# A change to a kernel

A Trainium2 kernel in Tile for eight cores. Each change is traced through the code before it is run; then its result is given, and at the end why.

## The inputs

From the reference program:

~~~python
D_MODEL = 2048
BATCH = 1
SEQ = 256
DEPTH = 1
CHUNK = 64
N_META = 16
CONV_WIDTH = D_MODEL // 2
CONV_GROUPS = 8
CONV_KERNEL = 31
HEAD_DIM = 128
N_DELTA_HEADS = (D_MODEL // 2) // HEAD_DIM
DELTA_WIDTH = N_DELTA_HEADS * HEAD_DIM
SHORT_CONV = 4
MIX_WIDTH = CONV_WIDTH + DELTA_WIDTH
N_GROUPS = 4
EXPERTS_PER_GROUP = 8
N_EXPERTS = N_GROUPS * EXPERTS_PER_GROUP
TOP_K = 2
D_EXPERT = 512
EPS = 1e-6
IN_COLS = 2 * CONV_WIDTH + 4 * DELTA_WIDTH + 2 * N_DELTA_HEADS
kernel_name = 'hybrid_conformer_deltanet_hmoe'
_drawn_inputs = setup_float32
def setup_float32(seed: int = 0) -> dict:
    key = jax.random.key(0)
    ks = jax.random.split(key, 24)
    f32 = jnp.float32
    def nrm(k, shape, scale):
        return jax.random.normal(k, shape, f32) * scale
    dt = jnp.exp(jax.random.uniform(ks[9], (DEPTH, N_DELTA_HEADS), f32, math.log(1e-3), math.log(1e-1)))
    return {
        'x': nrm(ks[0], (BATCH, SEQ, D_MODEL), 1.0),
        'meta': nrm(ks[1], (N_META, D_MODEL), 1.0),
        'attn_norm': 1.0 + nrm(ks[2], (DEPTH, D_MODEL), 0.02),
        'w_in': nrm(ks[3], (DEPTH, D_MODEL, IN_COLS), D_MODEL ** -0.5),
        'conv_dw_w': nrm(ks[4], (DEPTH, CONV_KERNEL, CONV_WIDTH), CONV_KERNEL ** -0.5),
        'conv_dw_b': nrm(ks[5], (DEPTH, CONV_WIDTH), 0.02),
        'conv_ln_g': 1.0 + nrm(ks[6], (DEPTH, CONV_WIDTH), 0.02),
        'conv_ln_b': nrm(ks[7], (DEPTH, CONV_WIDTH), 0.02),
        'short_conv_w': nrm(ks[8], (DEPTH, SHORT_CONV, 3 * DELTA_WIDTH), SHORT_CONV ** -0.5),
        'a_log': jnp.log(jax.random.uniform(ks[10], (DEPTH, N_DELTA_HEADS), f32, 1.0, 16.0)),
        'dt_bias': dt + jnp.log(-jnp.expm1(-dt)),
        'delta_norm_g': 1.0 + nrm(ks[11], (DEPTH, HEAD_DIM), 0.02),
        'w_out': nrm(ks[12], (DEPTH, MIX_WIDTH, D_MODEL), MIX_WIDTH ** -0.5),
        'ffn_norm': 1.0 + nrm(ks[13], (DEPTH, D_MODEL), 0.02),
        'w_group': nrm(ks[14], (DEPTH, D_MODEL, N_GROUPS), D_MODEL ** -0.5),
        'b_group': nrm(ks[15], (DEPTH, N_GROUPS), 0.01),
        'w_router': nrm(ks[16], (DEPTH, D_MODEL, N_EXPERTS), D_MODEL ** -0.5),
        'b_router': nrm(ks[17], (DEPTH, N_EXPERTS), 0.01),
        'w_gate': nrm(ks[18], (DEPTH, N_EXPERTS, D_MODEL, D_EXPERT), D_MODEL ** -0.5),
        'w_up': nrm(ks[19], (DEPTH, N_EXPERTS, D_MODEL, D_EXPERT), D_MODEL ** -0.5),
        'w_down': nrm(ks[20], (DEPTH, N_EXPERTS, D_EXPERT, D_MODEL), D_EXPERT ** -0.5),
        'final_norm': 1.0 + nrm(ks[21], (D_MODEL,), 0.02),
    }
def setup_float32(seed=0):
    import zlib
    import numpy as np
    out = dict(_drawn_inputs(seed))
    spreads = {}
    factors = {'attn_norm': 3.403,
     'conv_ln_g': 12.531,
     'conv_ln_b': 24.536,
     'delta_norm_g': 3.714,
     'ffn_norm': 2.875,
     'b_group': 177.141,
     'b_router': 5.294,
     'final_norm': 21.144,
     'conv_dw_b': 3.368}
    for name, (base, spread) in spreads.items():
        noise = np.random.default_rng([zlib.crc32(name.encode()), seed]).standard_normal(out[name].shape)
        drawn = base * np.exp(spread * noise) if base else spread * noise
        out[name] = jnp.asarray(drawn.astype(out[name].dtype))
    for name, factor in factors.items():
        out[name] = (out[name] * factor).astype(out[name].dtype)
    return out
def setup_inputs():
    return {k: jnp.asarray(v).astype(jnp.bfloat16) for k, v in setup_float32(0).items()}
~~~

## The kernel

This version passes the check below. Parts that the changes do not touch are left out, as marked.

~~~python
import numpy as np
import ml_dtypes
from concourse import mybir
import concourse.bass as bass
F32 = mybir.dt.float32
F16 = mybir.dt.float16
BF16 = mybir.dt.bfloat16
I32 = mybir.dt.int32
U32 = mybir.dt.uint32
ACT = mybir.ActivationFunctionType
ALU = mybir.AluOpType
AX = mybir.AxisListType
ALL8 = [list(range(8))]
# ... lines 14 to 20 stand in the diff
    return {
        "conv_dw_w": (None, None, S8),
        "conv_dw_b": (None, S8),
        "conv_ln_g": (None, S8),
        "conv_ln_b": (None, S8),
        "w_router": (None, S8, None),
        "w_group": (None, S8, None),
        "a_log": (None, S8),
        "dt_bias": (None, S8),
        "w_out": (None, None, S8),
    }
def kernel(tc, ins, outs):
    nc = tc.nc
    v, s, g, pe, sy = nc.vector, nc.scalar, nc.gpsimd, nc.tensor, nc.sync
    out = outs[0]
    pid_sp = nc.sync.partition_id()
    pid_act = nc.scalar.partition_id()
    pid_dve = nc.vector.partition_id()
    def bc(ap, shape):
        return ap.broadcast_to(shape)
    ptab = nc.inline_tensor((1.0 * np.arange(8)).astype(np.float32).reshape(8, 1), name="pidtab")
    cst = tc.alloc_tile_pool(name="cst", bufs=1)
    wpool = tc.alloc_tile_pool(name="wpool", bufs=7)
    late = tc.alloc_tile_pool(name="late", bufs=1)
    ptp = tc.alloc_tile_pool(name="ptp", bufs=2, space=bass.MemoryType.PSUM)
    pmm = tc.alloc_tile_pool(name="pmm", bufs=4, space=bass.MemoryType.PSUM)
    pbk = tc.alloc_tile_pool(name="pbk", bufs=2, space=bass.MemoryType.PSUM)
    mx = tc.alloc_tile_pool(name="mx", bufs=1)
    def ps(shape, dt=F32, name="mm"):
        return pmm.tile(shape, dt, tag="mm", name=name)
    def pst_(shape, dt=F32, name="tp"):
        return ptp.tile(shape, dt, tag="tp", name=name)
# ... lines 53 to 68 left out
    R_FN, R_CW, R_CB, R_LG, R_LB, R_NG, R_FS = 28, 44, 75, 76, 77, 78, 79
    NV = 81
# ... lines 71 to 75 left out
    sy.dma_start(out=xm, in_=ins["meta"][:, :])
    s.dma_start(out=vecA[:, :], in_=ins["attn_norm"][0].rearrange("(j p) -> j p", p=128))
    for q in range(3):
        s.dma_start(out=vecS[4 * q:4 * q + 4, :],
                    in_=ins["short_conv_w"][0, :, bass.ds(pid_act * 128 + 1024 * q, 128)])
    sy.dma_start(out=xt[:, 0, :], in_=ins["x"][0, 0:128, :])
    sy.dma_start(out=xt[:, 1, :], in_=ins["x"][0, 128:256, :])
    wbd = mx.tile([128, 16, 16], BF16, name="wbd")
    with nc.allow_non_contiguous_dma(reason="gate columns"):
        sy.dma_start(out=wbd[:], in_=ins["w_in"][0, :, 6144:6160].rearrange("(j p) c -> p j c", p=128))
    adt = cst.tile([128, 2], BF16, name="adt")
    GA, GB, Q, K, V, Z = range(6)
    def load_seg(sg):
        sy.dma_start(out=win[sg],
                     in_=ins["w_in"][0, :, bass.ds(pid_sp * 128 + 1024 * sg, 128)].rearrange("(j p) c -> p j c", p=128))
# ... lines 91 to 94 left out
    sy.dma_start(out=vecB[16:47, :], in_=ins["conv_dw_w"][0])
    sy.dma_start(out=vecB[47:48, :], in_=ins["conv_dw_b"][:, :])
    sy.dma_start(out=vecB[48:49, :], in_=ins["conv_ln_g"][:, :])
    sy.dma_start(out=vecB[49:50, :], in_=ins["conv_ln_b"][:, :])
    sy.dma_start(out=vecB[50:51, :], in_=ins["delta_norm_g"][:, :])
    sy.dma_start(out=vecB[0:16, :], in_=ins["ffn_norm"][0].rearrange("(j p) -> j p", p=128))
    sy.dma_start(out=vecB[51:53, :],
                 in_=ins["ffn_norm"][0, bass.ds(pid_sp * 256, 256)].rearrange("(j p) -> j p", p=128))
# ... lines 103 to 105 left out
    sy.dma_start(out=pidf[:], in_=ptab[bass.ds(pid_sp, 1), 0].partition_broadcast(128))
    wo = late.tile([128, 16, 256], BF16, tag="b8a", name="wo")
    wor = ins["w_out"][0].rearrange("(k p) d -> p k d", p=128)
    sy.dma_start(out=wo[:, 8:16, :], in_=wor[:, 8:16, :])
    sy.dma_start(out=wo[:, 0:8, :], in_=wor[:, 0:8, :])
    xres = late.tile([128, 2, 256], BF16, name="xres")
    sy.dma_start(out=xres[:], in_=ins["x"][0, :, bass.ds(pid_sp * 256, 256)].rearrange("(b p) d -> p b d", p=128))
    wrb = late.tile([128, 2, 36], BF16, name="wrb")
    sy.dma_start(out=wrb[:, :, 0:4], in_=ins["w_group"][0].rearrange("(j p) c -> p j c", p=128))
    sy.dma_start(out=wrb[:, :, 4:36], in_=ins["w_router"][0].rearrange("(j p) c -> p j c", p=128))
    biasb = late.tile([128, 36], BF16, name="biasb")
    sy.dma_start(out=biasb[:, 0:4], in_=ins["b_group"][0].partition_broadcast(128))
    sy.dma_start(out=biasb[:, 4:36], in_=ins["b_router"][0].partition_broadcast(128))
    chain, deep = [], [False]
    def wload(out_, in_, after=None):
        d = sy.dma_start(out=out_, in_=in_)
        k = 3 if deep[0] else 2
        if len(chain) >= k:
            tc.add_manual_dep(d.ins, chain[-k], SYNC, reason="bounded prefetch")
        if chain:
            tc.add_manual_dep(d.ins, chain[-1], NOSYNC, reason="order")
        if after is not None:
            tc.add_manual_dep(d.ins, after, SYNC, reason="exchange first")
        chain.append(d.ins.name)
    def load_gu(name, e, after=[None] * 4):
        w = slot16(f"{name}{e}")[:].rearrange("p (j f) -> p j f", j=16)
        for h in range(4):
            wload(w[:, 4 * h:4 * h + 4, :],
                  ins[name][0, bass.ds(pid_sp + 8 * e, 1), 512 * h:512 * h + 512, :].rearrange("o (j p) f -> p (o j) f", p=128), after[h])
        return w
    def load_dn(n):
        w = slot16(f"wd{n}")[:].rearrange("p (e j f) -> p e j f", e=4, j=4)
        for e in range(4):
            wload(w[:, e], ins["w_down"][0, bass.ds(pid_sp + 8 * e, 1), :, 512 * n:512 * n + 512].rearrange("o (j p) f -> p (o j) f", p=128))
        return w
    WG, WU = [None] * 4, [None] * 4
    WG[0] = load_gu("w_gate", 0)
    WU[0] = load_gu("w_up", 0)
    WG[1] = load_gu("w_gate", 1)
    last_pe = [None]
    def inorder(r):
        if last_pe[0] is not None:
            tc.add_manual_dep(r.ins, last_pe[0], NOSYNC, reason="PE order")
        last_pe[0] = r.ins.name
        return r
    def mm(out_, lhsT, rhs, start=True, stop=True):
        return inorder(pe.matmul(out_, lhsT=lhsT, rhs=rhs, start=start, stop=stop))
    def tr(out_, in_, ident):
        return inorder(pe.transpose(out_, in_, ident))
# ... lines 155 to 160 left out
    id16 = cst.tile([128, 128], F16, name="id16")
    for t_ in (idb, idf, id16):
# ... lines 163 to 165 left out
    zf = mx.tile([128, 128], F32, tag="zt", bufs=1, name="zf")
# ... lines 167 to 172 left out
    sel_tmp = mx.tile([128, 128], F32, tag="zt", bufs=1, name="sel_tmp")
# ... lines 174 to 184 left out
    for b, hi, lo in ((32, bd[32], bd[16]), (64, bd[64], bd[32])):
        DM[b] = mx.tile([128, 128], F16, name=f"dm{b}")
        g.tensor_tensor(out=DM[b][:], in0=lo[:], in1=hi[:], op=ALU.subtract)
    DM[128] = mx.tile([128, 128], F16, name="dm128")
    g.tensor_scalar(out=DM[128][:], in0=bd[64][:], scalar1=-1.0, scalar2=None, op0=ALU.add)
# ... lines 190 to 193 left out
    oneb = cst.tile([128, 128], BF16, name="oneb")
    v.memset(oneb[:], 1.0)
# ... lines 196 to 200 left out
    def rsq(dst, src, scale, eps, shape, nm, after=None):
        x = cst.tile(shape, F32, name=nm + "x")
        i_ = v.tensor_scalar(out=x[:], in0=src, scalar1=scale, scalar2=eps, op0=ALU.mult, op1=ALU.add)
        if after is not None:
            tc.add_manual_dep(i_.ins, after.ins.name, NOSYNC, reason="order")
# ... lines 206 to 209 left out
    for _ in range(12):
        wp = pst_([128, 512], name="wp")
        mm(wp[:], warm2[:, 0:128], warm2[:])
# ... lines 213 to 216 left out
    s.preload_act_table_set("natural_log_exp_and_others")
# ... lines 218 to 220 left out
    r0_ = v.tensor_tensor_reduce(out=junk[:, 0, :], in0=xt[:, 0, :], in1=xt[:, 0, :], scale=1.0, scalar=0.0,
                                 op0=ALU.mult, op1=ALU.add, accum_out=ss[:, 1:2])
    tc.add_manual_dep(r0_.ins, w2_.ins.name, NOSYNC, reason="order")
    r1_ = s.activation(out=junk[:, 1, :], in_=xt[:, 1, :], func=ACT.Square, accum_out=ss[:, 2:3])
    vc = cst.tile([128, NV], F32, name="vc")
    pvA = psb([128, 16], BF16, name="pvA")
    tr(pvA[:], vecA[:], idb[0:16, 0:16])
    for _ in range(3):
        wp = pst_([128, 512], name="wp")
        mm(wp[:], warm2[:, 0:128], warm2[:])
    v.tensor_copy(vc[:, 0:16], pvA[:])
    pts = []
    pvS = psb([128, 12], BF16, name="pvS")
    for q in range(6):
        if q == 4:
            tr(pvS[:], vecS[:], idb[0:12, 0:12])
        nj = 3 if q < 5 else 1
        pt = (ps if q < 4 else pst_)([128, 3, 272], BF16, name=f"pt{q}")
        for jj in range(nj):
            j = 3 * q + jj
            for b in range(2):
                tr(pt[:, jj, 16 + 128 * b:144 + 128 * b], xt[:, b, 128 * j:128 * j + 128], idb[:])
            tr(pt[:, jj, 0:16], xm[:, 128 * j:128 * j + 128], idb[0:16, 0:16])
            pts.append(pt[:, jj, :])
    last_uv = r0_
    for j in range(16):
        if j in (7, 9, 11, 13, 15):
            prev_ = r1_ if j == 7 else last_uh
            last_uh = s.activation(out=uh[:, j, :], in_=pts[j], func=ACT.Copy, scale=vc[:, j:j + 1])
            tc.add_manual_dep(last_uh.ins, prev_.ins.name, NOSYNC, reason="order")
        else:
            prev_ = last_uv
            last_uv = v.tensor_scalar(out=uh[:, j, :], in0=pts[j], scalar1=vc[:, j:j + 1], scalar2=None, op0=ALU.mult)
            tc.add_manual_dep(last_uv.ins, prev_.ins.name, NOSYNC, reason="order")
    pvS_ = s.activation(out=vc[:, 16:28], in_=pvS[:], func=ACT.Copy)
    tc.add_manual_dep(pvS_.ins, last_uh.ins.name, NOSYNC, reason="order")
    rc = mx.tile([128, 3], F32, name="rc")
    rc_ = rsq(rc[:], ss[:], 1.0 / 2048, EPS, [128, 3], "r1", last_uv)
    for k in (4, 5, 6, 7, 8, 9, 10, 11, 0, 1, 2, 3):
        d_ = g.tensor_scalar(out=dsc[:, k, :], in0=idb[:], scalar1=vc[:, R_SC + k:R_SC + k + 1], scalar2=None, op0=ALU.mult)
        tc.add_manual_dep(d_.ins, rc_.ins.name, NOSYNC, reason="order")
    dr = mx.tile([128, 272], F32, tag="w1", bufs=1, name="dr")
# ... lines 263 to 266 left out
    for _ in range(3):
        wp = psb([128, 512], name="wp")
# ... lines 269 to 302 left out
    tc.add_manual_dep(v.tensor_copy(adf[:], adt[:]).ins, last_dr.ins.name, NOSYNC, reason="order")
# ... lines 304 to 309 left out
    tc.add_manual_dep(s.activation(out=nega[:], in_=adf[:, 0:1], func=ACT.Exp).ins, last_uh.ins.name, NOSYNC, reason="order")
# ... lines 311 to 318 left out
    def preload(name, after):
        i_ = s.preload_act_table_set(name)
        tc.add_manual_dep(i_.ins, after.ins.name, NOSYNC, reason="order")
        return i_
# ... lines 323 to 351 left out
    def ul_part(j0, j1):
        for j in UL[j0:j1]:
            u_ = v.scalar_tensor_tensor(out=ul[:, j, :], in0=pts[j], scalar=vc[:, j:j + 1], in1=uh[:, j, :], op0=ALU.mult, op1=ALU.subtract)
            tc.add_manual_dep(u_.ins, last_uv.ins.name, SYNC, reason="order")
# ... lines 356 to 429 left out
    def dv_taps(a, b):
        for i in range(a, b):
            k = T_DV[i]
            w = vc[:, R_CW + k:R_CW + k + 1]
            if i == 0:
                v.tensor_scalar(out=res["accD"][:], in0=res["y32"][:, k:k + 256], scalar1=w, scalar2=res["cb2"][:], op0=ALU.mult, op1=ALU.add)
            else:
                v.scalar_tensor_tensor(out=res["accD"][:], in0=res["y32"][:, k:k + 256], scalar=w, in1=res["accD"][:], op0=ALU.mult, op1=ALU.add)
    bulk = bulk_gen()
    def fill(n):
        for _ in range(n):
            f = next(bulk, None)
            if f is None:
# ... lines 443 to 447 left out
    s.activation(out=gc[:], in_=pgc[:], func=ACT.Copy)
# ... lines 449 to 451 left out
    pgb = ps([128, 3, 128], name="pgb")
    for b in range(3):
        mm(pgb[:, b, :], bc(gl[:, b:b + 1], [128, 128]), upf[:])
# ... lines 455 to 463 left out
    pG = ps([128, 3, 128], name="pG")
# ... lines 465 to 467 left out
    for b in range(3):
        mm(pss[:, b:b + 1], blk(sqk, b), oneb[:, 0:1])
    df = mx.tile([128, 3, 128], F32, tag="ua", bufs=1, name="df")
    v.tensor_tensor(out=df[:], in0=pgb[:], in1=bc(gc[:].unsqueeze(2), [128, 3, 128]), op=ALU.subtract)
    decT = xD[:, 0:384].rearrange("p (b c) -> p b c", b=3)
    decS = mx.tile([128, 3, 128], F32, name="decS")
    v.tensor_tensor(out=decS[:], in0=df[:], in1=bc(pos[:].unsqueeze(1), [128, 3, 128]), op=ALU.max)
    exps = [s.activation(out=decS[:], in_=decS[:], func=ACT.Exp, scale=-1.0)]
    kss = mx.tile([128, 3], F32, name="kss")
    v.tensor_scalar(out=kss[:], in0=pss[:], scalar1=4 * EPS, scalar2=None, op0=ALU.add)
# ... lines 478 to 480 left out
    v.reciprocal(br2[:], kss[:])
    v.tensor_tensor(out=br2[:], in0=br2[:], in1=beta[:], op=ALU.mult)
    DS16 = xD[:, 768:1152].rearrange("p (b c) -> p b c", b=3)
    v.tensor_tensor(out=DS16[:], in0=decS[:], in1=bc(nbd16[:].unsqueeze(1), [128, 3, 128]), op=ALU.mult)
    v.tensor_tensor(out=decT[:], in0=df[:], in1=bc(neg[:].unsqueeze(1), [128, 3, 128]), op=ALU.min)
    exps.append(s.activation(out=decT[:], in_=decT[:], func=ACT.Exp))
    egB = xD[:, 384:768].rearrange("p (b c) -> p b c", b=3)
    exps.append(s.activation(out=egB[:], in_=pgb[:], func=ACT.Exp))
    egc = mx.tile([128, 3], F32, name="egc")
    exps.append(s.activation(out=egc[:], in_=gc[:], func=ACT.Exp))
    kdc = mx.tile([128, 3], F32, name="kdc")
    kdc_ = s.activation(out=kdc[:], in_=df[:, :, 127], func=ACT.Exp)
    ld_ = preload("silu_and_others", kdc_)
    for x_ in exps:
        tc.add_manual_dep(ld_.ins, x_.ins.name, NOSYNC, reason="order")
# ... lines 496 to 500 left out
    for b in (32, 64, 128):
        DSm[b] = mx.tile([128, 2, 128], F16, name=f"DSm{b}")
        g.tensor_tensor(out=DSm[b][:], in0=decS[:, 1:3, :], in1=bc(DM[b][:].unsqueeze(1), [128, 2, 128]), op=ALU.mult)
    ul_part(12, 16)
    fill(14)
    P = mx.tile([128, 3, 128], F16, tag="P", bufs=3, name="P0")
# ... lines 507 to 509 left out
    for b in range(3):
        tr(pQT[:, b, :], P[:, b, :], id16[:])
    Qm = mx.tile([128, 3, 128], F16, tag="Q", bufs=3, name="Q0")
    v.tensor_copy(Qm[:], pQT[:])
    Gs = mx.tile([128, 2, 128], F16, name="Gs")
    for b in range(2):
        s.activation(out=Gs[:, b], in_=pG[:, 1 + b, :], func=ACT.Copy, scale=br2[:, 1 + b:2 + b])
# ... lines 517 to 521 left out
    for b in range(3):
        tr(pkt[:, b, :], blk(kT, b), id16[:])
    kbg = mx.tile([128, 3, 128], F16, name="kbg")
    kd = mx.tile([128, 2, 128], F16, name="kd")
    for b in range(3):
        if b:
            s.activation(out=kbg[:, b, :], in_=pkt[:, b, :], func=ACT.Copy, scale=bgc[:, b:b + 1])
        if b < 2:
            s.activation(out=kd[:, b, :], in_=pkt[:, b, :], func=ACT.Copy, scale=kdc[:, b:b + 1])
    fill(8)
    idB = bc(id16[:].unsqueeze(1), [128, 3, 128])
    X = mx.tile([128, 3, 128], F16, tag="X", bufs=2, name="X1")
    v.tensor_tensor(out=X[:], in0=P[:], in1=idB, op=ALU.add)
    Zt = mx.tile([128, 3, 128], F16, tag="Z", bufs=2, name="Z1")
    v.tensor_tensor(out=Zt[:], in0=Qm[:], in1=idB, op=ALU.add)
# ... lines 537 to 539 left out
    def acc2(name, base, lhs, rhs, n):
        p = ps([128, n, 128], name=name)
        for b in range(n):
            mm(p[:, b, :], id16[:], base[:, b, :], start=True, stop=False)
            mm(p[:, b, :], lhs[:, b, :], rhs[:, b, :], start=False, stop=True)
        return p
    def upd(name, base, lhs, rhs, n):
        p = ps([128, n, 128], name=name)
        for b in range(n):
            mm(p[:, b, :], id16[:], base[:, b, :], start=True, stop=False)
            mm(p[:, b, :], lhs[:, b, :], rhs[:, b, :], start=False, stop=True)
        return p
    def square(st, P, Qm):
        pP = ps([128, 3, 128], name=f"pP{st}")
        mmn(pP, Qm, P, 3)
        pQ = ps([128, 3, 128], name=f"pQ{st}")
        mmn(pQ, P, Qm, 3)
        P2 = mx.tile([128, 3, 128], F16, tag="P", bufs=3, name=f"P{st + 1}")
        s.activation(out=P2[:], in_=pP[:], func=ACT.Copy)
        Q2 = mx.tile([128, 3, 128], F16, tag="Q", bufs=3, name=f"Q{st + 1}")
        v.tensor_copy(Q2[:], pQ[:])
        return P2, Q2
    def update(st, X, Zt, P, Qm):
        pX = upd(f"pX{st}", X, Qm, X, 3)
        X2 = mx.tile([128, 3, 128], F16, tag="X", bufs=2, name=f"X{st + 2}")
        v.tensor_copy(X2[:], pX[:])
        pZ = upd(f"pZ{st}", Zt, P, Zt, 3)
        Z2 = mx.tile([128, 3, 128], F16, tag="Z", bufs=2, name=f"Z{st + 2}")
        s.activation(out=Z2[:], in_=pZ[:], func=ACT.Copy)
# ... lines 569 to 572 left out
    X, Zt = update(0, X, Zt, Pa, Qa)
    fill(2)
    Pc, Qc = square(2, Pb, Qb)
    X, Zt = update(1, X, Zt, Pb, Qb)
    fill(2)
    X, Zt = update(2, X, Zt, Pc, Qc)
# ... lines 579 to 583 left out
    def meta_state():
        pvt = pst_([128, 3, 128], F16, name="pvt")
        for b in range(3):
            tr(pvt[:, b, :], blk(res["yv"], b), id16[:])
        for b in range(3):
            s.activation(out=vb[:, b, :], in_=pvt[:, b, :], func=ACT.Copy, scale=hbeta[:, b:b + 1])
        pu0 = ps([128, 128], name="pu0")
# ... lines 591 to 593 left out
        s.activation(out=vn[:, 0, :], in_=pu0[:], func=ACT.Copy)
        pS0 = ps([128, 128], name="pS0")
        mm(pS0[:], kd[:, 0, :], vn[:, 0, :])
        S[0] = mx.tile([128, 128], F16, name="S0")
        s.activation(out=S[0][:], in_=pS0[:], func=ACT.Copy)
    X = X[:, 1:3, :]
    Zt = Zt[:, 1:3, :]
    for i, b in enumerate((32, 64, 128)):
        pp_ = ps([128, 2, 128], name=f"pp{b}")
        mmn(pp_, E[b], Zt, 2)
        Pp = mx.tile([128, 2, 128], F16, tag="Pp", bufs=2, name=f"Pp{b}")
        v.tensor_copy(Pp[:], pp_[:])
        pz = ps([128, 2, 128], name=f"pz{b}")
        px = ps([128, 2, 128], name=f"px{b}") if b != 128 else None
        fill(7)
        for q in range(2):
            mm(pz[:, q, :], id16[:], Zt[:, q, :], start=True, stop=False)
            mm(pz[:, q, :], X[:, q, :], Pp[:, q, :], start=False, stop=True)
        Zn = mx.tile([128, 2, 128], F16, tag="Zn", bufs=2, name=f"Zn{b}")
        v.tensor_copy(Zn[:], pz[:])
        if b != 128:
            for q in range(2):
                mm(px[:, q, :], id16[:], X[:, q, :], start=True, stop=False)
                mm(px[:, q, :], Pp[:, q, :], X[:, q, :], start=False, stop=True)
            Xn = mx.tile([128, 2, 128], F16, tag="Xn", bufs=2, name=f"Xn{b}")
            s.activation(out=Xn[:], in_=px[:], func=ACT.Copy)
            X = Xn[:]
# ... lines 621 to 630 left out
    pw = ps([128, 2, 128], name="pw")
# ... lines 632 to 644 left out
    s.activation(out=qsq[:], in_=yq[:, 16:272], func=ACT.Square, scale=float(np.sqrt(128.0 * EPS)))
    fill(3)
    for b in (1, 2):
        pu = ps([128, 128], name=f"pu{b}")
# ... lines 649 to 652 left out
        if b == 1:
            pst1 = ps([128, 128], name="pS1")
            mm(pst1[:], kd[:, 1, :], vn[:, 1, :])
            S[1] = mx.tile([128, 128], F16, name="S1")
            v.scalar_tensor_tensor(out=S[1][:], in0=S[0][:], scalar=egB[:, 1, 127:128], in1=pst1[:], op0=ALU.mult, op1=ALU.add)
            fill(5)
    po = ps([128, 2, 128], name="po")
    for b in (1, 2):
        mm(po[:, b - 1, :], S[b - 1][:], qdT[:, b - 1, :], start=True, stop=False)
        mm(po[:, b - 1, :], vn[:, b, :], intraT[:, b - 1, :], start=False, stop=True)
    fill(1000)
    def conv_tail():
        cvc, pvr = res["cvc"], res["pvr"]
        cr = mx.tile([128, 256], F32, tag="g1", bufs=4, name="cr")
        rsq_wide(cr[:], pvr[:], 4 * EPS)
        v.tensor_tensor(out=cvc[:], in0=cvc[:], in1=cr[:], op=ALU.mult)
        m32 = mx.tile([128, 256], F32, tag="g1", bufs=4, name="m32")
        s.activation(out=m32[:], in_=cvc[:], func=ACT.Silu, scale=vc[:, R_LG:R_LG + 1], bias=vc[:, R_LB:R_LB + 1])
        v.tensor_copy(mixc[:, 0, :], m32[:])
        v.tensor_tensor(out=mixc[:, 1, :], in0=m32[:], in1=mixc[:, 0, :], op=ALU.subtract)
        return cc.remote_dma_broadcast_einops(ec[:], mixc[:], remote_sem=sem_c, repeat="R p c t -> S p R c t")
    mixd = late.tile([128, 256], F16, name="mixd")
# ... lines 675 to 681 stand in the diff
    sem_d, sem_c, sem_l, sem_h = cc.sems
    ncv = conv_tail()
    zg = res["zg"]
    pof = po[:].rearrange("p b t -> p (b t)")
    osq = mx.tile([128, 256], BF16, name="osq")
    s.activation(out=osq[:], in_=pof, func=ACT.Square, scale=float(128.0 ** -0.5))
    pms = ps([128, 256], name="pms")
    mm(pms[:], oneb[:], qsq[:], start=True, stop=False)
    mm(pms[:], oneb[:], osq[:], start=False, stop=True)
    of = mx.tile([128, 256], F32, name="of")
    v.scalar_tensor_tensor(out=of[:], in0=pof, scalar=vc[:, R_NG:R_NG + 1], in1=zg[:], op0=ALU.mult, op1=ALU.mult)
    orr = mx.tile([128, 256], F32, name="orr")
    rsq_wide(orr[:], pms[:], EPS * EPS * 128.0)
    last_mix = v.tensor_tensor(out=mixd[:], in0=of[:], in1=orr[:], op=ALU.mult)
    nd = cc.remote_dma_broadcast_einops(ed[:], mixd[:], remote_sem=sem_d, repeat="R p t -> S p R t")
    for i_ in range(14):
        wp = pst_([128, 512], name="wp2")
        mm(wp[:], oneb[:], warm2[:])
# ... lines 700 to 704 left out
    pmm = tc.alloc_tile_pool(name="pm2", bufs=6, space=bass.MemoryType.PSUM)
    mo = tc.alloc_tile_pool(name="mo", bufs=1)
    ph = [ps([128, 256], name=f"ph{b}") for b in range(2)]
    ph_first = None
    for b in range(2):
        for c in range(2):
            for r in range(8):
                f_ = mm(ph[b][:], ec[:, r, c, 128 * b:128 * b + 128], wo[:, r, :], start=(c == 0 and r == 0), stop=False)
                ph_first = ph_first or f_.ins.name
    for b in range(2):
        for r in range(8):
            mm(ph[b][:], ed[:, r, 128 * b:128 * b + 128], wo[:, 8 + r, :], start=False, stop=(r == 7))
    h2 = late.tile([128, 2, 256], F32, name="h2")
    for b in range(2):
        v.tensor_tensor(out=h2[:, b, :], in0=ph[b][:], in1=xres[:, b, :], op=ALU.add)
    wrf = late.tile([128, 2, 36], F32, name="wrf")
    for j in range(2):
        w_ = v.tensor_scalar(out=wrf[:, j, :], in0=wrb[:, j, :], scalar1=vc[:, R_FS + j:R_FS + j + 1], scalar2=None, op0=ALU.mult)
        tc.add_manual_dep(w_.ins, last_mix.ins.name, NOSYNC, reason="DVE order")
    ph2 = ps([128, 2, 2, 128], name="ph2")
# ... lines 725 to 729 left out
    s.activation(out=h2T[:, 1], in_=ph2[:, 1], func=ACT.Copy)
    lgp = late.tile([128, 2, 37], F32, name="lgp")
# ... lines 732 to 734 left out
    pl = ps([128, 2, 36], name="pl")
# ... lines 736 to 739 left out
    nl = cc.remote_dma_broadcast_einops(el[:], lgp[:].rearrange("p b c -> p (b c)"), remote_sem=sem_l, repeat="R p c -> S p R c")
    h2b = late.tile([128, 2, 256], BF16, name="h2b")
    preload("abs_reciprocal_sqrt_and_small", s.activation(out=h2b[:], in_=h2[:], func=ACT.Copy))
    nh = cc.remote_dma_broadcast_einops(e2[:], h2b[:], remote_sem=sem_h, repeat="R p c t -> S p c R t")
    cc.wait_inc(sem_l, nl, acquire=[el[:]])
    cc.wait_inc(sem_h, nh, acquire=[e2[:]])
    col.__exit__(None, None, None)
    WU[1] = load_gu("w_up", 1)
    WG[2] = load_gu("w_gate", 2, [ph_first, None, None, None])
    lg = mo.tile([128, 2, 37], F32, name="lg")
    lg_ = v.tensor_reduce(out=lg[:].rearrange("p b c -> p (b c)"), in_=el[:].rearrange("p r c -> p c r"), axis=AX.X, op=ALU.add)
    after = lg_.ins.name
    WU[2] = load_gu("w_up", 2, [None, after, None, None])
    deep[0] = True
    WG[3] = load_gu("w_gate", 3)
    for i_ in range(5):
        wp = pst_([128, 512], name="wp3")
        w_ = mm(wp[:], oneb[:], wo[:, 0:2, :])
        if i_ == 0:
            tc.add_manual_dep(w_.ins, lg_.ins.name, SYNC, reason="order")
    r2 = mo.tile([128, 2], F32, name="r2")
    preload("exp_and_others", s.activation(out=r2[:], in_=lg[:, :, 36], func=ACT.Abs_reciprocal_sqrt, scale=1.0 / 2048, bias=epst[:, 0:1]))
    lo = mo.tile([128, 2, 36], F32, name="lo")
    for b in range(2):
        v.scalar_tensor_tensor(out=lo[:, b, :], in0=lg[:, b, 0:36], scalar=r2[:, b:b + 1], in1=biasb[:], op0=ALU.mult, op1=ALU.add)
    gm = mo.tile([128, 2], F32, name="gm")
    v.tensor_reduce(out=gm[:], in_=lo[:, :, 0:4], axis=AX.X, op=ALU.max)
    pen = mo.tile([128, 2, 4], F32, name="pen")
    for b in range(2):
        pen_ = v.tensor_scalar(out=pen[:, b], in0=lo[:, b, 0:4], scalar1=gm[:, b:b + 1], scalar2=-1e30, op0=ALU.is_lt, op1=ALU.mult)
    gd = mo.tile([128, 2, 4], F32, name="gd")
    gd_ = v.tensor_tensor(out=gd[:], in0=lo[:, :, 0:4], in1=bc(gm[:].unsqueeze(2), [128, 2, 4]), op=ALU.subtract)
    ge = mo.tile([128, 2, 4], F32, name="ge")
    s.activation(out=ge[:], in_=gd[:], func=ACT.Exp)
    le = mo.tile([128, 2, 4, 8], F32, name="le")
    tc.add_manual_dep(gd_.ins, pen_.ins.name, NOSYNC, reason="order")
    v.tensor_tensor(out=le[:], in0=lo[:, :, 4:36].rearrange("p b (g e) -> p b g e", g=4), in1=bc(pen[:].unsqueeze(3), [128, 2, 4, 8]), op=ALU.add)
    top = mo.tile([128, 2, 8], F32, name="top")
    idx = mo.tile([128, 2, 8], U32, name="idx")
    for b in range(2):
        v.max(out=top[:, b, :], in_=le[:, b].rearrange("p g e -> p (g e)"))
        v.max_index(out=idx[:, b, :], in_max=top[:, b, :], in_values=le[:, b].rearrange("p g e -> p (g e)"))
    iot4 = mo.tile([128, 4], F32, name="iot4")
    g.iota(iot4[:], pattern=[[8, 4]], base=0, channel_multiplier=0, allow_small_or_imprecise_dtypes=True)
    g.tensor_scalar(out=iot4[:], in0=iot4[:], scalar1=pidf[:], scalar2=None, op0=ALU.add)
    iotC = mo.tile([128, C], F32, name="iotC")
    g.iota(iotC[:], pattern=[[1, C]], base=1, channel_multiplier=0, allow_small_or_imprecise_dtypes=True)
    upb = mo.tile([128, 128], BF16, name="upb")
    g.tensor_copy(upb[:], upf[:])
    oh = mo.tile([128, 2, 2, 4], F32, name="oh")
    v.tensor_tensor(out=oh[:], in0=bc(idx[:, :, 0:2].unsqueeze(3), [128, 2, 2, 4]),
                    in1=bc(iot4[:].unsqueeze(1).unsqueeze(1), [128, 2, 2, 4]), op=ALU.is_equal)
# ... lines 792 to 811 stand in the diff
    v.tensor_reduce(out=slot[:], in_=slot4[:], axis=AX.X, op=ALU.add)
# ... lines 813 to 852 stand in the diff
            j = 4 * q + jj
            for b in range(2):
                pe_last = pe.matmul(pgt[:, jj, :], lhsT=e2f[:, b, 128 * j:128 * j + 128], rhs=sel[:, b], start=(b == 0), stop=(b == 1))
        for jj in range(4):
            j = 4 * q + jj
            gcol = vc[:, R_FN + j:R_FN + j + 1]
            if j % 2:
# ... lines 860 to 865 stand in the diff
    pwb = ps([128, 4, C], name="pwb")
    for e in range(4):
        for b in range(2):
            mm(pwb[:, e, :], bc(wt[:, b, e:e + 1], [128, 128]), sel01[:, b], start=(b == 0), stop=(b == 1))
    s.activation(out=wB[:, :, 0:C], in_=pwb[:], func=ACT.Copy)
    selT = mo.tile([128, 2, 128], F16, name="selT")
    pst = ptp.tile([128, 2, 128], F16, tag="tp", name="pst")
    for b in range(2):
# ... lines 874 to 908 stand in the diff
            gl_ = sy.dma_start(out=gown[:, n, :], in_=ins["final_norm"][bass.ds(pid_sp * 64 + 512 * n, 64)].partition_broadcast(128))
            tc.add_manual_dep(gl_.ins, after, SYNC, reason="exchange first")
    fo = late.tile([128, 2, 4, 8, 64], BF16, tag="b8a", name="fo")
    sent = {}
    def rs_piece(n):
        c2.wait_inc(c2.sems[n], sent[n], acquire=[rin[:, n]])
        prr = ps([128, 128], name=f"prr{n}")
        for r in range(8):
            pe.matmul(prr[:], lhsT=idb[:], rhs=rin[:, n, r].rearrange("p b d -> p (b d)"), start=(r == 0), stop=False)
        pe.matmul(prr[:], lhsT=idb[:], rhs=e2own[:, n].rearrange("p b d -> p (b d)"), start=False, stop=True)
        h3f = mo.tile([128, 66], F32, tag="h3", bufs=2, name=f"h3{n}")
        h3 = h3f[:, 0:64].bitcast(BF16)
        pv = prr[:].rearrange("p (b d) -> p b d", b=2)
        hs = h3f[:, 64:66]
        v.tensor_tensor(out=h3.rearrange("p (b d) -> p b d", b=2), in0=pv, in1=bc(gown[:, n].unsqueeze(1), [128, 2, 64]), op=ALU.mult)
        for b in range(2):
            s.activation(out=jf[:, b], in_=pv[:, b], func=ACT.Square, accum_out=hs[:, b:b + 1])
        sent[4 + n] = c2.remote_dma_broadcast_einops(fa[:, n], h3f[:], remote_sem=c2.sems[4 + n], repeat="R p d -> S p R d")
    jf = mo.tile([128, 2, 64], F32, name="jf")
    for n in range(4):
        wd = WD[n]
        py = ps([128, 512], name=f"py{n}")
        for e in range(4):
            for f in range(4):
                pe.matmul(py[:], lhsT=hidT[:, e, f, 0:C], rhs=wd[:, e, f, :], start=(e == 0 and f == 0), stop=(e == 3 and f == 3))
        y = mo.tile([128, 512], F16, tag="y", bufs=2, name=f"y{n}")
        s.activation(out=y[:], in_=py[:], func=ACT.Copy)
# ... lines 936 to 943 stand in the diff
        sent[n] = c2.remote_dma_broadcast_einops(rin[:, n], acc[:], remote_sem=c2.sems[n], rearrange="R p b (S d) -> S p R b d", sizes={"S": 8})
        if n >= 1:
            rs_piece(n - 1)
    rs_piece(3)
    for n in range(4):
        c2.wait_inc(c2.sems[4 + n], sent[4 + n], acquire=[fa[:, n]])
    col2.__exit__(None, None, None)
    fsum = mo.tile([128, 2], F32, name="fsum")
    v.tensor_reduce(out=fsum[:], in_=fa[:, :, :, 64:66].rearrange("p n r b -> p b n r"), axis=AX.XY, op=ALU.add)
    rf = mo.tile([128, 2], F32, name="rf")
    s.activation(out=rf[:], in_=fsum[:], func=ACT.Abs_reciprocal_sqrt, scale=1.0 / 2048, bias=epst[:, 0:1])
    for b in range(2):
        for h in range(2):
            for n in (2 * h, 2 * h + 1):
                part = fo[:, b, n]
                src = fa[:, n, :, 32 * b:32 * b + 32].bitcast(BF16)
                if b == 1 and n == 2:
                    s.activation(out=part, in_=src, func=ACT.Copy, scale=rf[:, b:b + 1])
                else:
                    v.tensor_scalar(out=part, in0=src, scalar1=rf[:, b:b + 1], scalar2=None, op0=ALU.mult)
            sy.dma_start(out=out[0, 128 * b:128 * b + 128, 1024 * h:1024 * h + 1024],
                         in_=fo[:, b, 2 * h:2 * h + 2].rearrange("p n r d -> p (n r d)"))
    for p in (mo, pmm, ptp, late, wpool, cst):
        p.release()
~~~

## The check

Each version is built for the chip and then run in the instruction-level simulator with its race detector on. The run must end, and the outputs must be finite and agree with the reference within bounds. A version can fail by a data race, a semaphore race, a deadlock, NaN or inf, wrong values, a read of memory that it has not written, or a refusal by the build. The simulator fills memory that was never written with NaN and refuses most reads of bytes that still belong to an earlier tile. Tile gives a tile its slot at its first write; tiles of one tag take their slots in the order in which the code first writes them, while other ready work may be reordered; a deadlock over slots is found when the kernel is built.

## Change 1, to the kernel above

~~~diff
--- before.py
+++ after.py
@@ -14,7 +14,7 @@
 S8 = ("core_a", "core_b", "hbm")
 EPS = 1e-6
 C = 128
-W = 64
+W = 96
 NOSYNC = mybir.DependencyInfo(mybir.DependencyClass.NoSync, mybir.DependencyReason.DATA)
 SYNC = mybir.DependencyInfo(mybir.DependencyClass.Sync, mybir.DependencyReason.DATA)
 def input_shard_spec():
@@ -675,7 +675,7 @@
     mixc = late.tile([128, 2, 256], BF16, name="mixc")
     ed = late.tile([128, 8, 256], F16, tag="b4", name="ed")
     ec = late.tile([128, 8, 2, 256], BF16, tag="b8b", name="ec")
-    e2 = late.tile([128, 2, 8, 256], BF16, name="e2")
+    e2 = late.tile([128, 2, 8, 256], BF16, tag="e2", name="e2")
     el = late.tile([128, 8, 74], F32, name="el")
     col = tc.collective(replica_groups=ALL8, shared_outs=[ed[:], ec[:], e2[:], el[:]], sems=4)
     cc = col.__enter__()
@@ -792,20 +792,22 @@
     mk = mo.tile([128, 2, 4], BF16, name="mk")
     v.tensor_tensor(out=mk[:], in0=oh[:, :, 0], in1=oh[:, :, 1], op=ALU.add)
     pr = ps([128, 2, 4], name="pr")
-    pc = ps([128, 2, 4], name="pc")
-    zb = mo.tile([128, 2, 4], BF16, name="zb")
-    g.memset(zb[:], 0.0)
+    pc = ps([128, 9], name="pc")
+    thr = mo.tile([128, 9], BF16, name="thr")
+    g.memset(thr[:, 0:4], 0.0)
+    g.memset(thr[:, 4:5], -C / 128.0)
+    g.memset(thr[:, 5:9], -W / 128.0)
     mm(pr[:], upb[:], mk[:], start=True, stop=False)
     mm(pr[:, 1, :], oneb[:], mk[:, 0, :], start=False, stop=False)
     for e in range(3):
         for b in range(2):
             mm(pr[:, :, e + 1:4], oneb[:], bc(mk[:, b, e:e + 1].unsqueeze(1), [128, 2, 3 - e]), start=False, stop=(e == 2 and b == 1))
-    mm(pc[:], oneb[:], zb[:], start=True, stop=False)
-    for b in range(2):
-        mm(pc[:, 1, :], oneb[:], mk[:, b, :], start=False, stop=False)
-    for e in range(3):
+    mm(pc[:], oneb[:], thr[:], start=True, stop=False)
+    for b in range(2):
+        mm(pc[:, 5:9], oneb[:], mk[:, b, :], start=False, stop=False)
+    for e in range(4):
         for b in range(2):
-            mm(pc[:, 0, e + 1:4], oneb[:], bc(mk[:, b, e:e + 1], [128, 3 - e]), start=False, stop=(e == 2 and b == 1))
+            mm(pc[:, e + 1:5], oneb[:], bc(mk[:, b, e:e + 1], [128, 4 - e]), start=False, stop=(e == 3 and b == 1))
     slot4 = mo.tile([128, 2, 4], F32, name="slot4")
     v.tensor_tensor(out=slot4[:], in0=pr[:], in1=mk[:], op=ALU.mult)
     slot = mo.tile([128, 2], F32, name="slot")
@@ -813,40 +815,105 @@
     sel = mo.tile([128, 2, C], F16, name="sel")
     for b in range(2):
         se_ = v.tensor_scalar(out=sel[:, b], in0=iotC[:], scalar1=slot[:, b:b + 1], scalar2=r2[:, b:b + 1], op0=ALU.is_equal, op1=ALU.mult)
-    cnt = mo.tile([1, 2, 4], I32, name="cnt")
-    cn_ = v.tensor_scalar(out=cnt[:], in0=pc[0:1], scalar1=float(C), scalar2=None, op0=ALU.min)
-    tc.add_manual_dep(cn_.ins, se_.ins.name, NOSYNC, reason="order")
+    over = mo.tile([1, 1], I32, name="over")
+    ov_ = v.tensor_reduce(out=over[:], in_=pc[0:1, 4:9], axis=AX.X, op=ALU.max)
+    tc.add_manual_dep(ov_.ins, se_.ins.name, NOSYNC, reason="order")
     ET = mybir.EngineType
-    first = [nc.values_load(cnt[0:1, 0, e:e + 1], engines=[ET.DVE], min_val=0, max_val=C) for e in range(4)]
-    many = [nc.values_load(cnt[0:1, 1, e:e + 1], engines=[ET.DVE, ET.PE, ET.Activation], min_val=0, max_val=C) for e in range(4)]
-    pg = mo.tile([128, 2], F32, name="pg")
-    tc.add_manual_dep(v.tensor_reduce(out=pg[:], in_=ge[:], axis=AX.X, op=ALU.add).ins, se_.ins.name, NOSYNC, reason="order")
-    v.reciprocal(pg[:], pg[:])
-    w12 = mo.tile([128, 2, 2], F32, name="w12")
-    dv = mo.tile([128, 2], F32, name="dv")
-    tc.add_manual_dep(v.tensor_tensor(out=dv[:], in0=top[:, :, 1], in1=top[:, :, 0], op=ALU.subtract).ins, se_.ins.name, NOSYNC, reason="order")
-    ev = mo.tile([128, 2], F32, name="ev")
-    preload("silu_and_others", s.activation(out=ev[:], in_=dv[:], func=ACT.Exp))
-    v.tensor_scalar(out=dv[:], in0=ev[:], scalar1=1.0, scalar2=None, op0=ALU.add)
-    v.reciprocal(dv[:], dv[:])
-    v.tensor_tensor(out=w12[:, :, 0], in0=dv[:], in1=pg[:], op=ALU.mult)
-    v.tensor_tensor(out=w12[:, :, 1], in0=w12[:, :, 0], in1=ev[:], op=ALU.mult)
-    ow = mo.tile([128, 2, 2, 4], F32, name="ow")
-    v.tensor_tensor(out=ow[:].rearrange("p b k e -> p (b k) e"), in0=oh[:].rearrange("p b k e -> p (b k) e"),
-                    in1=bc(w12[:].rearrange("p b k -> p (b k)").unsqueeze(2), [128, 4, 4]), op=ALU.mult)
+    too_many = nc.values_load(over[0:1, 0:1], engines=[ET.DVE, ET.PE, ET.Activation, ET.SP],
+                              skip_runtime_bounds_check_because="compared with 0 only")
+    def token_weights(sfx, after=None):
+        pg = mo.tile([128, 2], F32, name="pg" + sfx)
+        i0 = v.tensor_reduce(out=pg[:], in_=ge[:], axis=AX.X, op=ALU.add)
+        v.reciprocal(pg[:], pg[:])
+        w12 = mo.tile([128, 2, 2], F32, name="w12" + sfx)
+        dv = mo.tile([128, 2], F32, name="dv" + sfx)
+        i1 = v.tensor_tensor(out=dv[:], in0=top[:, :, 1], in1=top[:, :, 0], op=ALU.subtract)
+        if after is not None:
+            for i_ in (i0, i1):
+                tc.add_manual_dep(i_.ins, after.ins.name, NOSYNC, reason="order")
+        ev = mo.tile([128, 2], F32, name="ev" + sfx)
+        ev_ = s.activation(out=ev[:], in_=dv[:], func=ACT.Exp)
+        v.tensor_scalar(out=dv[:], in0=ev[:], scalar1=1.0, scalar2=None, op0=ALU.add)
+        v.reciprocal(dv[:], dv[:])
+        v.tensor_tensor(out=w12[:, :, 0], in0=dv[:], in1=pg[:], op=ALU.mult)
+        v.tensor_tensor(out=w12[:, :, 1], in0=w12[:, :, 0], in1=ev[:], op=ALU.mult)
+        ow = mo.tile([128, 2, 2, 4], F32, name="ow" + sfx)
+        v.tensor_tensor(out=ow[:].rearrange("p b k e -> p (b k) e"), in0=oh[:].rearrange("p b k e -> p (b k) e"),
+                        in1=bc(w12[:].rearrange("p b k -> p (b k)").unsqueeze(2), [128, 4, 4]), op=ALU.mult)
+        return ow, ev_
+    e2f = e2[:].rearrange("p b r t -> p b (r t)")
+    def overflow():
+        ow, _ = token_weights("o")
+        wov = mo.tile([128, 2, 4], F32, name="wov")
+        v.tensor_tensor(out=wov[:], in0=ow[:, :, 0, :], in1=ow[:, :, 1, :], op=ALU.add)
+        ov1 = mo.tile([128, 2, 4], F32, name="ov1")
+        v.tensor_tensor(out=ov1[:], in0=slot4[:], in1=bc(pc[:, 0:4].unsqueeze(1), [128, 2, 4]), op=ALU.subtract)
+        v.tensor_scalar(out=ov1[:], in0=ov1[:], scalar1=float(W), scalar2=None, op0=ALU.is_gt)
+        ov2 = mo.tile([128, 2, 4], F32, name="ov2")
+        v.tensor_scalar(out=ov2[:], in0=slot4[:], scalar1=float(C), scalar2=None, op0=ALU.is_gt)
+        v.tensor_tensor(out=ov1[:], in0=ov1[:], in1=ov2[:], op=ALU.max)
+        v.tensor_tensor(out=wov[:], in0=wov[:], in1=ov1[:], op=ALU.mult)
+        dg = mo.tile([128, 2, 128], F16, name="dg")
+        for b in range(2):
+            v.tensor_scalar(out=dg[:, b], in0=id16[:], scalar1=r2[:, b:b + 1], scalar2=None, op0=ALU.mult)
+        ug2 = late.tile([128, 16, 256], F16, tag="b8b", name="ug2")
+        for j in range(16):
+            pq = ps([128, 2, 128], name=f"pq{j}")
+            for b in range(2):
+                mm(pq[:, b], e2f[:, b, 128 * j:128 * j + 128], dg[:, b])
+            s.activation(out=ug2[:, j, :].rearrange("p (b t) -> p b t", b=2), in_=pq[:], func=ACT.Copy, scale=vc[:, R_FN + j:R_FN + j + 1])
+        hidO = mo.tile([128, 4, 4, 256], F16, tag="hidT", name="hidO")
+        def stage(src, nm):
+            w = mo.tile([128, 4, 512], BF16, tag="stg", bufs=2, name=nm)
+            sy.dma_start(out=w[:], in_=src.rearrange("o (j p) f -> p (o j) f", p=128))
+            return w
+        for e in range(4):
+            pgu = []
+            for nm in ("w_gate", "w_up"):
+                pp2 = [ps([128, 512], name=f"po{nm}{e}{b}") for b in range(2)]
+                for h in range(4):
+                    w = stage(ins[nm][0, bass.ds(pid_sp + 8 * e, 1), 512 * h:512 * h + 512, :], f"so{nm}{e}{h}")
+                    for jj in range(4):
+                        j = 4 * h + jj
+                        for b in range(2):
+                            mm(pp2[b][:], ug2[:, j, 128 * b:128 * b + 128], w[:, jj, :], start=(j == 0), stop=(j == 15))
+                pgu.append(pp2)
+            for b in range(2):
+                to = mo.tile([128, 512], F32, tag="te", bufs=2, name=f"to{e}{b}")
+                s.activation(out=to[:], in_=pgu[0][b][:], func=ACT.Silu)
+                ho = mo.tile([128, 512], F16, tag="y", bufs=2, name=f"ho{e}{b}")
+                v.scalar_tensor_tensor(out=ho[:], in0=pgu[1][b][:], scalar=wov[:, b, e:e + 1], in1=to[:], op0=ALU.mult, op1=ALU.mult)
+                pt_ = ptp.tile([128, 4, 128], F16, tag="tp", name=f"pho{e}{b}")
+                for f in range(4):
+                    tr(pt_[:, f, :], ho[:, 128 * f:128 * f + 128], id16[:])
+                v.tensor_copy(hidO[:, e, :, 128 * b:128 * b + 128], pt_[:])
+        for n in range(4):
+            pp2 = [ps([128, 512], name=f"pyo{n}{b}") for b in range(2)]
+            for e in range(4):
+                w = stage(ins["w_down"][0, bass.ds(pid_sp + 8 * e, 1), :, 512 * n:512 * n + 512], f"sd{n}{e}")
+                for f in range(4):
+                    for b in range(2):
+                        mm(pp2[b][:], hidO[:, e, f, 128 * b:128 * b + 128], w[:, f, :], start=(e == 0 and f == 0), stop=(e == 3 and f == 3))
+            for b in range(2):
+                v.tensor_copy(fb[:, b, 512 * n:512 * n + 512], pp2[b][:])
+    fb = mo.tile([128, 2, 2048], F16, name="fb")
+    g.memset(fb[:].rearrange("p b c -> p (b c)"), 0.0)
+    with tc.If(too_many > 0):
+        overflow()
+    ow, ev_ = token_weights("", se_)
+    preload("silu_and_others", ev_)
     wt = mo.tile([128, 2, 4], F16, name="wt")
     v.tensor_tensor(out=wt[:], in0=ow[:, :, 0, :], in1=ow[:, :, 1, :], op=ALU.add)
     sel01 = mo.tile([128, 2, C], F16, name="sel01")
     for b in range(2):
         v.tensor_scalar(out=sel01[:, b], in0=iotC[:], scalar1=slot[:, b:b + 1], scalar2=None, op0=ALU.is_equal)
-    e2f = e2[:].rearrange("p b r t -> p b (r t)")
-    ug = mo.tile([128, 16, 2 * C], F16, name="ug")
-    zz_ = g.memset(ug[:, :, C:2 * C], 0.0)
-    wB = mo.tile([128, 4, 2 * C], F16, name="wB")
-    g.memset(wB[:, :, C:2 * C], 0.0)
-    hidT = mo.tile([128, 4, 4, 2 * C], F16, name="hidT")
-    hz_ = v.memset(hidT[:].rearrange("p e f c -> p (e f c)"), 0.0)
-    tc.add_manual_dep(hz_.ins, last_mix.ins.name, NOSYNC, reason="order")
+    PW = C + W
+    ug = mo.tile([128, 16, PW], F16, name="ug")
+    g.memset(ug[:, :, C:PW], 0.0)
+    wB = mo.tile([128, 4, PW], F16, name="wB")
+    g.memset(wB[:, :, C:PW], 0.0)
+    hidT = mo.tile([128, 4, 4, PW], F16, tag="hidT", name="hidT")
+    g.memset(hidT[:].rearrange("p e f c -> p (e f c)"), 0.0)
     for q in range(4):
         pgt = ps([128, 4, C], name=f"pgt{q}")
         for jj in range(4):
@@ -860,6 +927,10 @@
                 s.activation(out=ug[:, j, 0:C], in_=pgt[:, jj, :], func=ACT.Copy, scale=gcol)
             else:
                 v.tensor_scalar(out=ug[:, j, 0:C], in0=pgt[:, jj, :], scalar1=gcol, scalar2=None, op0=ALU.mult)
+    cnt = mo.tile([1, 3], I32, name="cnt")
+    v.tensor_scalar(out=cnt[:], in0=pc[0:1, 1:4], scalar1=float(C), scalar2=None, op0=ALU.min)
+    first = [0] + [nc.values_load(cnt[0:1, e:e + 1], engines=[ET.DVE], min_val=0, max_val=C,
+                                  skip_runtime_bounds_check_because="a count of tokens, at most C after the min above") for e in range(3)]
     e2own = mo.tile([128, 4, 2, 64], BF16, name="e2own")
     v.tensor_copy(e2own[:].rearrange("p n b c -> p b n c"),
                   e2f.rearrange("p b (n c) -> p b n c", n=4)[:, :, :, bass.ds(pid_dve * 64, 64)])
@@ -874,35 +945,35 @@
         pe.transpose(pst[:, b, :], sel01[:, b], id16[:])
     s.activation(out=selT[:], in_=pst[:], func=ACT.Copy)
     rin = late.tile([128, 4, 8, 2, 64], BF16, tag="b8b", name="rin")
-    fa = mo.tile([128, 4, 8, 66], F32, name="fa")
+    fa = late.tile([128, 4, 8, 66], F32, tag="e2", name="fa")
     col2 = tc.collective(replica_groups=ALL8, shared_outs=[rin[:], fa[:]], sems=8, stream="out")
     c2 = col2.__enter__()
     WD = []
-    def window(e, k):
-        off = first[e] + W * k
-        uw = mo.tile([128, 16, W], F16, tag="uw", bufs=2, name=f"uw{e}{k}")
-        v.tensor_copy(uw[:], ug[:, :, bass.ds(off, W)])
-        pgu = [ps([128, 4, W], name=f"pg{q}{e}{k}") for q in range(2)]
+    for e in range(4):
+        off = first[e]
+        win_ = (lambda t: t[:, :, bass.ds(off, W)]) if e else (lambda t: t[:, :, 0:W])
+        if e:
+            uw = mo.tile([128, 16, W], F16, tag="uw", bufs=2, name=f"uw{e}")
+            v.tensor_copy(uw[:], win_(ug))
+        else:
+            uw = win_(ug)
+        pgu = [ps([128, 4, W], name=f"pg{q}{e}") for q in range(2)]
         for q, w in ((0, WG[e]), (1, WU[e])):
             for f in range(4):
                 for j in range(16):
                     pe.matmul(pgu[q][:, f, :], lhsT=w[:, j, 128 * f:128 * f + 128], rhs=uw[:, j, :], start=(j == 0), stop=(j == 15))
-        te = mo.tile([128, 4, W], F32, tag="te", bufs=2, name=f"te{e}{k}")
+            if q == 0 and e == 0:
+                WU[3] = load_gu("w_up", 3)
+        te = mo.tile([128, 4, W], F32, tag="te", bufs=2, name=f"te{e}")
         te_ = s.activation(out=te[:], in_=pgu[0][:], func=ACT.Silu)
-        v.tensor_tensor(out=te[:], in0=te[:], in1=bc(wB[:, e, bass.ds(off, W)].unsqueeze(1), [128, 4, W]), op=ALU.mult)
-        v.tensor_tensor(out=hidT[:, e, :, bass.ds(off, W)], in0=te[:], in1=pgu[1][:], op=ALU.mult)
-        return te_
-    for e in range(4):
-        te_ = window(e, 0)
-        with tc.If(many[e] > W):
-            window(e, 1)
-        if e == 0:
-            WU[3] = load_gu("w_up", 3)
+        if e == 3:
+            preload("abs_reciprocal_sqrt_and_small", te_)
+        v.tensor_tensor(out=te[:], in0=te[:], in1=bc(win_(wB)[:, e].unsqueeze(1), [128, 4, W]), op=ALU.mult)
+        v.tensor_tensor(out=win_(hidT[:, e]), in0=te[:], in1=pgu[1][:], op=ALU.mult)
         if e < 3:
             WD.append(load_dn(len(WD)))
         if e == 1:
             WD.append(load_dn(len(WD)))
-    s.preload_act_table_set("abs_reciprocal_sqrt_and_small")
     gown = mo.tile([128, 4, 64], BF16, name="gown")
     with nc.allow_non_contiguous_dma(reason="own columns"):
         for n in range(4):
@@ -936,8 +1007,13 @@
         acc = mo.tile([128, 2, 512], BF16, tag="acc", bufs=2, name=f"acc{n}")
         for b in range(2):
             pa = ps([128, 512], name=f"pa{b}{n}")
-            pe.matmul(pa[:], lhsT=selT[:, b, :], rhs=y[:], start=True, stop=True)
-            if b:
+            fbn = fb[:, b, 512 * n:512 * n + 512]
+            if n == 3:
+                pe.matmul(pa[:], lhsT=id16[:], rhs=fbn, start=True, stop=False)
+            pe.matmul(pa[:], lhsT=selT[:, b, :], rhs=y[:], start=(n < 3), stop=True)
+            if n < 3:
+                v.tensor_tensor(out=acc[:, b], in0=pa[:], in1=fbn, op=ALU.add)
+            elif b:
                 s.activation(out=acc[:, b], in_=pa[:], func=ACT.Copy)
             else:
                 v.tensor_copy(acc[:, b], pa[:])
~~~

### Trace

1. Hunks in order.
 - `W` 64 → 96.
 - `e2` gains tag "e2" in `late`.
 - `pc` becomes [128, 9] with `thr`, replacing `zb`.
 - `cnt`/`first`/`many` give way to `over`/`too_many`. `token_weights` and `overflow` are new: tags b8b, hidT, stg, te, y, mm and tp.
 - `fb` [128, 2, 2048] F16 and one `tc.If` are added; `ug`, `wB`, `hidT` shrink to PW = 224.
 - `cnt` becomes [1, 3] and moves after the gather.
 - `fa` moves to `late` tag "e2".
 - The window function with an If becomes one window per expert. Expert 0 is static, and `WU[3]` loads after its gate matmuls.
 - `acc` adds `fb`, by VectorE for n < 3 and by an identity matmul for n = 3.

2. Are the nine columns of `pc` right? The opening matmul has start=True over all nine, so each column is written before it accumulates. Ones over 128 partitions times -C/128 = -1 gives -128 in column 4; -0.75 gives -96 in columns 5 to 8. Both are exact in bf16. The prefix loop adds expert 0 to columns 1..4, expert 1 to 2..4, and expert 3 to column 4 only (width 1). Column 0 stays 0, columns 1..3 are offsets, column 4 is total - 128, and columns 5..8 are count - 96. There is one clear in that bank at the start and only adds after it. The arithmetic holds.

3. Does the branch see the right value? `over` takes the maximum of `pc[0:1, 4:9]`: one PSUM input and an I32 SBUF output on VectorE. The values are whole numbers and often negative. If a negative value were taken as positive, the branch would run with an all-zero mask `ov1`, so `wov` and `fb` would be zero anyway. The engines listed are DVE, PE, Activation and SP. `overflow` uses `v`, `s`, `mm`/`tr` and `sy` only, with no GpSimd instruction inside. The branch covers its engines.

4. Is every selected token counted exactly once? A token's two experts share a group, since `pen` excludes the other groups. This core owns `pid + 8e`, one expert per group, so a token has at most one slot here. The main path drops slot > 128 and a position within its expert > 96. `ov2` takes the first and `ov1` (`slot4 - pc[:, 0:4] > W`) the second. Unselected entries have `slot4` 0, so neither fires. A window reaching into the next expert's slots meets zero in `wB` for this expert. The two sets partition the tokens.

5. Do the dynamic windows stay in bounds? `cnt` is at most 128 and 128 + 96 = 224 = PW. Trip e=0 uses `t[:, :, 0:96]`; e=1 uses `first[1]` = column 1 of `pc`; e=3 uses column 3. `win_(hidT[:, e])` is [128, 4, 96], and `win_(wB)[:, e]` is [128, 96], broadcast to the same shape. All register-offset operands are on VectorE, the one engine that loads `first`. A psum tile of 4*96*4 = 1536 bytes fits a bank. The pads of `ug` and `wB` and all of `hidT` are memset before use, so the later read of `hidT[..., 0:C]` finds no unwritten bytes.

6. Do the PSUM slots suffice? `pc` is held across the If until `cnt`. Inside, two gate and two up tiles are live, 4 + 1 = 5 of 6. In the down phase there are 2 + 1, with the next pair able to overlap. After the If, `pgt` needs one at a time while `pc` holds one. The tp tag keeps its two banks. No cycle.

7. Can the weight loads wait in a circle? `WG0 WU0 WG1 WU1 WG2 WU2 WG3` fill seven slots without needing expert compute. `WU[3]` takes WG0's slot, whose last reader is the q=0, e=0 group already written above it. The downs follow WU0, WG1, WU1 and one from expert 2. The staging loads have their own tag of two slots. That closes.

8. Can a peer write `fa` while `e2` is still read? `e2` readers are the overflow matmuls, `pgt` and the `e2own` copy, all written before `tc.collective(... shared_outs=[rin[:], fa[:]])`. With one slot for the tag (`late` has bufs=1), Tile makes the new tile wait for the old one's accessors, and `fa` is declared to that collective before any send. `rin` likewise follows `ec` and then `ug2` on b8b. The `fa` slot is 4*8*66*4 = 8448 bytes against 8192 for `e2`. Order is carried by the collective entry.

9. Is the shared "hidT" tag safe? `hidO` is 8192 bytes and `hidT` 7168. `hidO` is first written in the branch and `hidT` by the GpSimd memset after it, the same order as in code. `to`/`te` and `ho`/`y` follow the same order. `fb` is memset, perhaps overwritten in the branch, then read; one tile carries the dependencies.

10. Are activation tables right across the branch? The branch runs Exp, Copy and Silu; after it Exp runs again, then the silu preload. The Trainium skill, in its ScalarE activation tables page, states that loads are placed per block, so a branch that changes the set is reloaded for.

11. Does SBUF still fit? The changes in bytes are:
 - `fb` +8192, `stg` +8192, `dg` +512, small tiles about +300;
 - `uw` +2048, `te` +2048;
 - `ug` -1024, `wB` -256, `fa` -8448 from `mo`, and the `e2` slot +256.
 Net growth is about 11.8 KB. Printed `mo` tiles sum to about 57.4 KB, printed `late` near 37.8 KB, plus 112 KiB of weights if `slot16` draws on `wpool`. The SBUF page of the Trainium skill gives about 208 KiB usable, 212992 bytes. The printed parts come to about 209.8 KB before `cst` and the left-out tiles such as `h2T`. The sum cannot be completed, because `slot16`, `h2T` and parts of `cst` are left out. This stays the open risk, with little room.

12. Are the final sums legal? For n < 3, `acc` = `pa` (PSUM) + `fbn` (SBUF), one PSUM input. For n = 3 the identity matmul starts and the selT matmul stops in the same bank, same columns. `jf`, `rin` and `sent` are unchanged in order.

13. PE order: `mm` and `tr` inside the branch move `last_pe`, so the next outside `mm` has a NOSYNC edge to an instruction in the If. Program order on the same engine already agrees with it. No contradiction appears.

14. Weighing: no race, lost token or slot cycle follows from the printed lines. The riskiest new access is the remote write to `fa` over `e2`, closed by the tag dependency taken at the second collective's entry. A space refusal is the leading alternative, not shown. A pass is forecast.

Verdict before the run: it passes the check (chance of passing: 71 in 100).

### Result

The version was refused by the build.

~~~text
ValueError: Not enough space for pool "mo" with 60.03125 kb per partition, max_allocated=0 in MemoryType.SB. There was 55.6875 kb per partition left
Pool allocated at kernel.py:789
~~~

## Trying a fix

The message is about SBUF: pool "mo" asks for 60.03125 kb per partition and 55.6875 kb is left, so it is 4.34375 kb, or 4448 bytes, too large. Change 1 adds to "mo" the 8192 bytes of `fb` and, under the new tag "stg", two staging slots of 4 x 512 x 2 = 4096 bytes. The tag "uw" is charged separately: two slots of 16 x 96 x 2 = 3072 bytes. Moving `fa` to `late` does not pay for this. Yet `stage` runs only inside `overflow`, and every `uw` is first written after that branch, so the two never need to be live together. A repair has to free 4448 bytes. One shared tag of two 4096-byte slots frees 6144, whereas a single staging slot would free only 4096.

~~~diff
--- before.py
+++ after.py
@@ -865,5 +865,5 @@
         hidO = mo.tile([128, 4, 4, 256], F16, tag="hidT", name="hidO")
         def stage(src, nm):
-            w = mo.tile([128, 4, 512], BF16, tag="stg", bufs=2, name=nm)
+            w = mo.tile([128, 4, 512], BF16, tag="uw", bufs=2, name=nm)
             sy.dma_start(out=w[:], in_=src.rearrange("o (j p) f -> p (o j) f", p=128))
             return w
~~~

The pool falls by 6 kb to 54.03125 kb, under 55.6875. Staging tiles are first written inside the branch and `uw` after it, the order already relied on by "hidT", "te" and "y". The last staging readers are down matmuls that wait for no `uw`, so no circle forms. The remaining risk is a fault that the allocation refusal hid, in the branch, its PE order edges or the reuse of `e2` by `fa`. A pass is likelier. Chance of passing: 80 in 100.

The patched version passed the check.

The run confirms that the refusal was a matter of space in `mo`, and that the build accepts staging and `uw` in two shared slots. The output shown does not say whether the inputs made the branch run, so the pass alone does not show that the staging transfers were exercised. The patched version was not run on a chip. The patch cures the fault. It gives up separate slots, so a later `uw` waits for the staging tile whose slot it takes. By the printed shapes, one `stg` slot plus `dg` under tag "hidT" would free 4608 bytes, also enough; that was not run.

## Why change 1 failed

The deciding rule is the message's: a pool must fit in what the other pools leave. Before the change, by the message and the printed shapes, about 7392 bytes were spare. The change adds about 11584 bytes net to `mo` and 256 to the `e2` slot in `late`, 11840 together, which is that spare room plus the 4448 bytes missing.

On a chip. The build refuses this version, so no program exists and nothing reaches a chip.

The trace in hindsight. Step 11 had the right place and nearly the whole sum, then left it as "the open risk, with little room". Its 57.4 KB for `mo`, 37.8 KB for `late` and 112 KiB of weights total 209856 bytes, 3136 short of the 212992 it took as the limit. The pool's real size, 61472 bytes, is 4096 above the printed 57376, so left-out lines hold `mo` tiles that alone exceed those 3136 bytes.

It did not set the remaining printed names against that room. `vc` (`[128, NV]` F32, 324 bytes), `id16` and `oneb` (256 each) are printed `cst` tiles. `idb` serves as a 128-wide BF16 identity, another 256. `upf` is still read by `g.tensor_copy(upb[:], upf[:])`. `h2T[:, 1]` receives `ph2[:, 1]`; beside the F32 `wrf` it is likely F32, 2048 bytes. With any plausible `upf`, these pass the limit.

Step 14 then called the refusal "not shown" and forecast a pass. The refused build could not test steps 5, 7, 8 and 9 on bounds, slots and the reuse of `e2`; the patched version passed with those lines in place, apart from the staging tag, which step 7 had counted as one of its own.

To carry over. When a change adds a large tile and a staging tag to a pool in a nearly full kernel, add a lower bound for every live pool, including tiles known only from their uses. If a few KiB remain before those are counted, treat the refusal as the main forecast.
